# A change to a kernel

A Trainium2 kernel in raw Bass. Each change is traced through the code before it is run; then its result is given, and at the end why.

## The inputs

From the reference program:

~~~python
D_MODEL = 1024
BATCH = 1
SEQ = 2048
DEPTH = 1
DEC_BATCH = 8
DEC_SEQ = 8
PAST_LEN = 4096
PAGE_SIZE = 128
N_MIXERS = 4
W_GRP = D_MODEL // N_MIXERS
D_IN = 9 * W_GRP
LRU_HEADS = 4
LRU_HD = W_GRP // LRU_HEADS
LRU_CONV = 4
LRU_C = 8.0
SCONV_W = 3
S5_CH = 16
S5_GROUPS = W_GRP // S5_CH
S5_STATE = 64
ATT_HEADS = 4
HEAD_DIM = W_GRP // ATT_HEADS
PATTERNS = ((128, 1), (512, 4), (2048, 16))
MAX_WINDOW = 2048
Q_BLK = 128
REL_BUCKETS = 32
REL_MAX_DIST = 2048
N_GROUPS = 4
EXP_PER_GROUP = 8
N_EXPERTS = N_GROUPS * EXP_PER_GROUP
TOP_K = 2
D_EXPERT = 512
MOE_BLK = 128
EPS = 1e-6
NEG = -1e30
kernel_name = 'hybrid_parallel_groups_decode_step'
~~~

The reference program's inputs, by name, type and shape:

~~~text
x_prompt: float32 [1, 2048, 1024]
x_sample: float32 [8, 8, 1024]
c_prompt: float32 [1, 1024]
c_sample: float32 [8, 1024]
state_lru_h: float32 [1, 8, 256]
state_lru_conv: float32 [1, 8, 3, 256]
state_sconv: float32 [1, 8, 2, 256]
state_s5_re: float32 [1, 8, 16, 64]
state_s5_im: float32 [1, 8, 16, 64]
cache_win_k: float32 [1, 8, 2048, 4, 64]
cache_win_v: float32 [1, 8, 2048, 4, 64]
rel_bias: float32 [32, 4]
mod_w: float32 [1, 1024, 6144]
mod_b: float32 [1, 6144]
norm_mix: float32 [1, 1024]
norm_ffn: float32 [1, 1024]
w_in: float32 [1, 1024, 2304]
lru_conv_w: float32 [1, 4, 256]
lru_conv_b: float32 [1, 256]
lru_wa: float32 [1, 4, 64, 64]
lru_ba: float32 [1, 256]
lru_wx: float32 [1, 4, 64, 64]
lru_bx: float32 [1, 256]
lru_lambda: float32 [1, 256]
sconv_w: float32 [1, 3, 256]
s5_log_dt: float32 [1, 16]
s5_a_re: float32 [1, 16, 64]
s5_a_im: float32 [1, 16, 64]
s5_b_re: float32 [1, 16, 64, 16]
s5_b_im: float32 [1, 16, 64, 16]
s5_c_re: float32 [1, 16, 16, 64]
s5_c_im: float32 [1, 16, 16, 64]
s5_d: float32 [1, 256]
s5_glu_w: float32 [1, 256, 512]
s5_glu_b: float32 [1, 512]
q_norm: float32 [1, 64]
k_norm: float32 [1, 64]
out_norm: float32 [1, 1024]
w_out: float32 [1, 1024, 1024]
router_g_w: float32 [1, 1024, 4]
router_g_b: float32 [1, 4]
router_e_w: float32 [1, 1024, 32]
router_e_b: float32 [1, 32]
moe_w_gate: float32 [1, 32, 1024, 512]
moe_w_up: float32 [1, 32, 1024, 512]
moe_w_down: float32 [1, 32, 512, 1024]
~~~

## The kernel

This version passes the check below. Parts that the changes do not touch are left out, as marked.

~~~python
from contextlib import ExitStack
import numpy as np
import concourse.bass as bass
from concourse import mybir
F32 = mybir.dt.float32
I32 = mybir.dt.int32
ALU = mybir.AluOpType
ACT = mybir.ActivationFunctionType
AX = mybir.AxisListType
P = 128
D = 1024
KT = D // P
TP = 2048
NB, NS = 8, 8
# ... lines 15 to 58 left out
SECOND = ["att_exp", "att_max", "att_o", "att_pT", "att_ptA", "att_ptV", "att_pv", "att_s", "dest_ready", "g_mm",
# ... lines 60 to 72 left out
def build(nc, A, O):
    with ExitStack() as ctx:
        sems = {}
        def S(name):
            name = AGAIN.get(name, name)
            if name not in sems:
                sems[name] = ctx.enter_context(nc.semaphore(name))
            return sems[name]
        def linker(eng, name):
            count = [0]
            def link(ins):
                count[0] += 1
                ins.then_inc(S(name), 1)
                eng.wait_ge(S(name), count[0])
            return link
        arena = ctx.enter_context(nc.sbuf_tensor("arena", [P, 53200], F32))
        top = [0]
        def take(n, at=None):
            if at is None:
                at = top[0]
                top[0] += n
            assert at + n <= 53200, (at, n)
            return arena[:, at:at + n]
        bank = [ctx.enter_context(nc.psum_tensor(f"bank{i}", [P, 512], F32)) for i in range(8)]
        ident = take(P)
        ones = take(P)
        jmat = take(P)
        vec = take(NV)
        modT = take(16 * 9).rearrange("p (k b) -> p k b", b=9)
        sc1 = take(8 * 9).rearrange("p (k b) -> p k b", b=9)
        sm = take(400)
# ... lines 104 to 109 stand in the diff
        s5_at = top[0]
        s5p = take(16 * 16).rearrange("p (n g) -> p n g", n=16)
        s5b = take(4 * 256).rearrange("p (n g c) -> p n g c", n=4, g=16)
        pwr = take(9 * 16).rearrange("p (d g) -> p d g", g=16)
        pwi = take(9 * 16).rearrange("p (d g) -> p d g", g=16)
        rot = take(2 * 9 * 16).rearrange("p (r d g) -> p r d g", r=2, g=16)
        ff_at = top[0]
        ff = take(GH * 9 * 16).rearrange("p (g d c) -> p g d c", g=GH, d=9)
        toep = take(GH * P).rearrange("p (g m) -> p g m", g=GH)
        emat_at = top[0]
        emat = take(GH * P).rearrange("p (g m) -> p g m", g=GH)
        emat2 = take(GH * P).rearrange("p (g m) -> p g m", g=GH)
        hfin_at = top[0]
        hfin = take(272)
        hfin_p = hfin[:, 0:16]
        hfin_s = hfin[:, 16:144].rearrange("p (g b) -> p g b", g=16)
        h_at = top[0]
        hT = take(KT * T).rearrange("p (k t) -> p k t", k=KT)
        w_at = top[0]
        wz = take(3 * 1024).rearrange("p (n k m) -> p n k m", n=3, k=KT)
        zst = take(2 * T).rearrange("p (n t) -> p n t", n=2)
        m_at = top[0]
        BW = 2144
        buf = [take(BW) for _ in range(9)]
        m_end = top[0]
        wqkv = take(6144, w_at).rearrange("p (k n) -> p k n", k=KT)
        gain = take(512, w_at + 6144)
        qks = take(3 * 512, emat_at).rearrange("p (n c) -> p n c", n=3)
        v_at = top[0]
        vst = take(2 * 256).rearrange("p (n c) -> p n c", n=2)
        ksq = [take(512, w_at + 6656), take(512, emat_at + 3 * 512)]
        tst = take(512).rearrange("p (n c) -> p n c", n=4)
        kss = take(24).rearrange("p (n h) -> p n h", n=3)
        t1 = take(1024, s5_at).rearrange("p (h k) -> p h k", h=4)
        t2 = take(2048, s5_at + 1024).rearrange("p (h k) -> p h k", h=4)
        tabc = take(3088, s5_at)
        tabs = tabc
        rbx = take(4, s5_at + 3088)
        top[0] = s5_at + 3072
        grow = take(3072).rearrange("p (n d) -> p n d", n=3)
        ts = take(2056, s5_at + 3072)
        mw = take(48).rearrange("p (n h) -> p n h", n=12)
        hsel = take(4)
        so = take(64)
        sst = take(4)
        assert top[0] <= h_at
# ... lines 156 to 162 stand in the diff
        sss = take(1288, kc_at + 5120)
        qb = take(512, kc_at + 6408).rearrange("p (b n m) -> p b n m", b=NB, n=2)
        vc_at = top[0]
        xt = take(2 * 1024).rearrange("p (n d) -> p n d", n=2)
        x1 = take(2 * 1024).rearrange("p (n d) -> p n d", n=2)
        h2 = take(2 * 1024).rearrange("p (n d) -> p n d", n=2)
        h2T = take(2 * 1024).rearrange("p (n k t) -> p n k t", n=2, k=KT)
        vc = take(2 * 2560, vc_at).rearrange("p (n k c) -> p n k c", n=2, k=10)
        vn = take(512, vc_at + 5120).rearrange("p (b c) -> p b c", b=2)
        spp = take(1288, vc_at + 5632)
        sov = take(256, vc_at + 6920)
        spt = take(11 * P).rearrange("p (n m) -> p n m", n=11)
        rw = take(288).rearrange("p (k n) -> p k n", k=KT)
        rb = take(36)
        lgT = take(P)
        fold = take(36)
        osq = take(256)
        nrow = take(1024)
        assert top[0] <= m_at
        top[0] = m_at
# ... lines 183 to 193 left out
        assert top[0] <= 53200
# ... lines 195 to 197 left out
        top[0] = rt_at
# ... lines 199 to 207 left out
        payf = take(NT * 8, top[0] - NT * 8).rearrange("p (i k w) -> p i k w", i=NT, k=2)
# ... lines 209 to 214 left out
        assert top[0] <= kc_at
# ... lines 216 to 223 left out
        top[0] = s5_at
# ... lines 225 to 234 left out
        cur_at = top[0]
# ... lines 236 to 238 left out
        assert top[0] <= h_at
# ... lines 240 to 262 left out
        sk2_d = dram("sk2_d", (4, P, L2))
        sk3_d = dram("sk3_d", (4, NS, L3))
        att_d = dram("att_d", (2, TP, 264))
        smp_d = dram("smp_d", (NB, 4, NS, 64))
        h2_d = dram("h2_d", (T, D))
        tok_d = dram("tok_d", (P * NBLK, 4), I32)
        tok_v = tok_d.rearrange("(p b) w -> p b w", p=P)
        def zc(i, *cs):
            return [("z", i, c) for c in (cs or range(5))]
        def tile(i):
            return ([("qkv", i)] if i < NT else []) + ([("qkn", i - 1)] if 1 <= i <= NT else []) + ([("qkt", i - 2)] if i >= 2 else [])
        SCHEDULE = [("mod",), ("norm1",), *(("z", i, c) for c in range(3) for i in range(2)), ("modp", 0),
                    *(("z", i, c) for c in range(3, 5) for i in range(2)), ("s5par",), *zc(2), ("modp", 1), ("s5tab", 0), *zc(3),
                    ("s5prep", 0), *zc(4, 0, 1), ("s5a", 0, 0), *zc(4, 2), ("s5a", 0, 1), *zc(4, 3), ("s5a", 0, 2),
                    *zc(4, 4), *zc(5, 0), ("s5a", 0, 3), *zc(5, 1, 2), ("s5b", 0), *zc(5, 3, 4), *zc(6, 0), ("s5c", 0), ("s5tab", 1),
                    *zc(6, 1, 2, 3, 4), *zc(7, 0), ("s5prep", 1), *zc(7, 1, 2, 3), ("s5a", 1, 0), *zc(7, 4), *zc(8, 0), ("s5a", 1, 1),
                    *zc(8, 1), ("s5a", 1, 2), *zc(8, 2), ("s5a", 1, 3), *zc(8, 3, 4), ("s5b", 1), *zc(9, 0, 1, 2), ("s5c", 1),
                    *zc(9, 3, 4), *zc(10, 0, 1, 2), ("gluy",), *zc(10, 3, 4), ("tabl",), ("glu", 0), *zc(11, 0, 1), ("wq",), *zc(11, 2, 3, 4), ("glu", 1),
                    ("gluo",), ("sqC",), *tile(0), *tile(1), ("tab",), ("outC",), ("Ac", 0), *tile(2), ("outCn",), ("A", 0), ("Aw", 0), ("Ac", 1),
# ... lines 282 to 288 stand in the diff
                k0 = max(n - 1, 0)
                BLOCKS.append((0, c, n, k0, range(k0, n + 1)))
            for r in range(4):
                BLOCKS.append((1, c, r, c, range(4 * r, 4 * r + c + 1)))
        NU = 4 * len(BLOCKS)
        def unit(u):
            pair = [("au", u), ("au", u + 1)] if u % 2 == 0 else []
# ... lines 296 to 302 stand in the diff
            if hf < 2:
                for f, first in (("sS", 5), ("sV", 18)):
                    for p in range(2):
                        if 0 <= n - first - 6 * p < 3:
                            out.append((f, 2 * hf + p, n - first - 6 * p))
                if n == 13:
                    out += [("sB", hf), ("sE", hf)]
                if 15 <= n < 18:
                    out.append(("sT", hf, n - 15))
            return out
        def tiles(i, j):
            out = [[("pe", i - 1, 1), ("x", i - 1), ("m1", i + 1)],
                   [("m2", i + 1), ("l", i - 2), ("mx", i + 1), ("xt", i)],
                   [("m3", i + 1)],
                   [("n3", i - 1), ("l2", i - 2)],
                   [("pe", i, 0), ("ma", i + 2), ("st", i - 1)],
                   [("mo", i + 1)],
                   [("t", i - 1, 0)],
                   [("t", i - 1, 1)]][j]
# ... lines 322 to 396 left out
        def keys(rr, n, block):
# ... lines 398 to 402 left out
        def att_rows(block):
            ps, c, b, k, vt = BLOCKS[block]
            if ps:
                return att_d[1, 4 * QB * c:4 * QB * (c + 1)].rearrange("(m r) x -> r m x", r=4)[b]
            return att_d[0, QB * b:QB * b + QB]
# ... lines 408 to 422 left out
        def _(sp):
# ... lines 424 to 500 left out
            def bar(step, n):
# ... lines 502 to 509 left out
            def tabl(step):
                sp.wait_ge(S("s5_y"), 2)
                sp.wait_ge(S("s5_fin"), 2)
                sp.dma_start(tabc[0:33], A["tabc"]).then_inc(S("ld_tab"), 16)
                sp.dma_start(rbx[0:33], A["rbx"]).then_inc(S("ld_tab"), 16)
            def tab(step, n):
                if n == 0:
                    sp.wait_ge(S("tab_done"), 1)
                    sp.dma_start(tab_d, tabs[64:68]).then_inc(S("st_tab"), 16)
                if n == 1:
                    sp.wait_ge(S("st_tab"), 16)
                    for h in range(4):
                        row = tab_d[h:h + 1]
                        sp.dma_start(sk1_d[h], row[:, 0:L1].broadcast_to([P, L1])).then_inc(S("st_skew"), 16)
                        sp.dma_start(sk2_d[h], row[:, L1:L1 + L2].broadcast_to([P, L2])).then_inc(S("st_skew"), 16)
                        sp.dma_start(sk3_d[h], row[:, L1 + L2:].broadcast_to([8, L3])).then_inc(S("st_skew"), 16)
                if n == 2:
                    sp.wait_ge(S("st_skew"), 16 * 12)
                    for h in range(4):
# ... lines 529 to 534 stand in the diff
                        sp.dma_start(t1raw[:, h, :], bass.AP(tensor=sk1_d.tensor, offset=h * P * L1 + 127, ap=[[L1 - 1, P], [1, 256]])).then_inc(S("ld_t1"), 16)
                sp.wait_ge(S("st_qkT"), 32 * min(4 * c + 4, NT - 1) + 16 * (c == 4))
                sp.dma_start(qkT[:, 0:2, t0:t0 + w], qkT_d[0:2, :, t0:t0 + w].rearrange("n p t -> p n t")).then_inc(S(f"ld_q{c}"), 16)
                if c == 4:
                    sp.dma_start(kT_s, qkT_d[2:4, :, t0:t0 + w].rearrange("n p t -> p n t")).then_inc(S(f"ld_q{c}"), 16)
                if c < 4:
                    for q in range(2):
                        sp.wait_ge(S(f"st_v{q}"), 16 * (2 * c + 2))
                    v = O["v"][t0:t0 + w]
                    sp.dma_start(kT[:, 0:2 * TP].rearrange("p (c m) -> p c m", c=8)[:, :, QB * c:QB * c + QB],
                                 kT_d[:, :, QB * c:QB * c + QB]).then_inc(S(f"ld_q{c}"), 16)
                    for r in range(4):
                        sp.dma_start(v1[BK * r:BK * r + BK, 4 * c:4 * c + 4], v.rearrange("(b m r) c -> r m b c", m=BK, r=4)[r]).then_inc(S(f"ld_q{c}"), 16)
                    sp.dma_start(v2.rearrange("p (r n) c -> p r n c", n=4)[:, :, c], v.rearrange("(p r) c -> p r c", r=4)).then_inc(S(f"ld_q{c}"), 16)
            def att_out(step, u):
# ... lines 550 to 556 stand in the diff
            def row_att(step, i):
                t0 = i * P
# ... lines 559 to 566 stand in the diff
                    sp.wait_ge(S("st_smp"), 32)
                    for b in range(NB):
                        sp.dma_start(od[8 * b:8 * b + 8, i % 2].rearrange("p (h c) -> p h c", h=4),
                                     smp_d[b].rearrange("h s c -> s h c")).then_inc(S("ld_od"), 16)
            def row_in(step, i):
                r, t0 = rows(i), i * P
                if i >= 2:
                    sp.wait_ge(S("prj_mm"), 2 * (i - 1))
                sp.dma_start(mixl[:, i % 2, :, 0:r], mix_d[:, :, t0:t0 + r].rearrange("k p t -> p k t")).then_inc(S(f"ld_mix{i % 2}"), 16)
            def row_x(step, i):
                r, t0 = rows(i), i * P
                if i < 2:
                    sp.wait_ge(S("smp_o"), 2)
                else:
                    sp.wait_ge(S("x1_ready"), i - 1)
                sp.dma_start(xt[0:r, i % 2], A["x"][t0:t0 + r]).then_inc(S(f"ld_xt{i % 2}"), 16)
            def sample_rows(out, c, done):
                rows_of = mod_d[1:9, c * D:(c + 1) * D]
                sp.dma_start(out, rows_of.unsqueeze(1).broadcast_to([NB, NS, D])).then_inc(S(done), 16)
# ... lines 586 to 633 left out
            run({"mod": mod, "modp": modp, "z": z, "wq": wq, "qkv": qkv, "qkt": qkt, "tabl": tabl, "tabs": tab, "ldq": ldq, "bar": bar,
# ... lines 635 to 637 left out
        def _(pool):
# ... lines 639 to 726 left out
                pool.wait_ge(S("st_y5"), 16 * 2 * CL)
                for j in range(2):
                    pool.dma_start(buf[j][:, 0:T], y5_d[j]).then_inc(S("ld_glu"), 16)
            def out(step):
                row = {"outAn": 0, "outBn": 2, "outCn": 4}[step[0]]
                pool.wait_ge(S("out_normed"), OUTN[step[0][:-1]])
                for j in range(2):
                    pool.dma_start(mix_d[row + j], buf[OUTS[step[0][3]][j]][:, 0:T]).then_inc(S("st_mixd"), 16)
            def bar(step, n):
                if n == 1:
                    pool.wait_ge(S("st_mix"), 16 * 16)
                    pool.wait_ge(S("st_mixd"), 16 * 6)
                barrier(pool)(step, n)
            def smp(step):
                def keys(b):
                    if b >= 2:
                        pool.wait_ge(S("smp_s"), b - 1)
                    pool.dma_start(kc[:, b % 2], A["kc"][b]).then_inc(S(f"ld_kc{b % 2}"), 16)
# ... lines 745 to 750 stand in the diff
                    for b in range(4):
                        for h in range(4):
                            p0 = 32 * b + 8 * h
                            pool.dma_start(ts[p0:p0 + 8, :], bass.AP(tensor=sk3_d.tensor, offset=h * 8 * L3 + 7,
                                                                     ap=[[L3 - 1, 8], [1, 2056]])).then_inc(S("ld_ts"), 16)
                    pool.dma_start(hsel, A["hsel"]).then_inc(S("ld_ts"), 16)
# ... lines 757 to 763 stand in the diff
                pool.dma_start(rb[0:1], A["rb"]).then_inc(S("ld_wo"), 16)
                link(pool.memset(lgT, 0.0))
                link(pool.memset(lgT[96:P], 1.0))
                link(pool.tensor_copy(fold[0:HB], ident[0:HB, 0:36]))
                link(pool.tensor_copy(fold[HB:P], ident[HB:P, HB:HB + 36]))
                pool.sem_inc(S("fold_ready"), 1)
                pool.wait_ge(S("fold_ready"), 1)
                pool.dma_start(fold[HB + 36:HB + 37], A["rb"]).then_inc(S("ld_wo"), 16)
                pool.dma_start(nrow, A["nffn"].broadcast_to([P, D])).then_inc(S("ld_rows"), 16)
                values(6)
                values(7)
                pool.wait_ge(S("smp_exp"), 2)
                pool.dma_start(wo, A["w_out"]).then_inc(S("ld_wo"), 16)
                for q, c in enumerate((2, 4, 3)):
                    pool.dma_start(grow[:, q], mod_d[0:1, c * D:(c + 1) * D].broadcast_to([P, D])).then_inc(S("ld_rows"), 16)
            def rinit(step):
                pool.wait_ge(S("att_pT"), NU)
                pool.wait_ge(S("att_pv"), NU)
# ... lines 782 to 859 left out
            run({"gluo": gluo, "Ac": conv, "Aw": decay, "As": scan, "B": sconv, "outA": outA, "s5prep": s5prep, "s5c": s5_out, "gluy": gluy, "outAn": out, "outBn": out, "outCn": out,
                 "bar": bar, "smp": smp, "rinit": rinit, "sc": scatter, "moe": moe})
        @block.scalar
        def _(act):
# ... lines 864 to 868 left out
            def s5par(step):
                act.wait_ge(S("ld_s5"), 32)
                link(act.activation(s5p[:, 3], s5p[:, 2], ACT.Exp))
                act.sem_inc(S("s5_step"), 1)
                act.wait_ge(S("s5_ang"), 1)
                link(act.activation(s5p[:, 6], s5p[:, 4], ACT.Exp))
                link(act.activation(s5p[:, 13], s5p[:, 4], ACT.Exp, scale=float(CL)))
                link(act.activation(sm[:, 4:6], sm[:, 2:4], ACT.Exp))
# ... lines 877 to 879 left out
            def norm1(step):
# ... lines 881 to 888 left out
                def rstd(*cs):
                    for c in cs:
                        t0, w = CHUNKS[c]
                        act.wait_ge(S("norm1_mm"), c + 1)
                        link(act.activation(rst1[:, t0:t0 + w], bank[SUMB[c]][:, 0:w], ACT.Ln, bias=eps_c, scale=1.0 / D))
                    t = slice(CHUNKS[cs[0]][0], CHUNKS[cs[-1]][0] + CHUNKS[cs[-1]][1])
                    link(act.activation(rst1[:, t], rst1[:, t], ACT.Exp, scale=-0.5))
                    act.sem_inc(S("norm1_rstd"), len(cs))
                def affine(c):
# ... lines 898 to 900 left out
                    for k in range(AFK):
                        link(act.activation(hT[:, k, t0:t0 + w], hT[:, k, t0:t0 + w], ACT.Identity,
                                            bias=modT[:, k, 0:1], scale=1.0))
# ... lines 904 to 943 left out
            def lru(step, j):
# ... lines 945 to 947 left out
                for q, (dst, b) in enumerate(((buf[3], "ba"), (buf[0], "bx"))):
                    for c, (t0, w) in enumerate(CHUNKS):
                        n = base[step] + 5 * q + c
                        act.wait_ge(S("mx_full"), n + 1)
                        link(act.activation(dst[:, t0:t0 + w], mx(n)[:, 0:w], ACT.Sigmoid, bias=V(b, j)))
                        act.sem_inc(S(f"mx_free{n % RB}"), 1)
            def decay(step, j):
                act.wait_ge(S("mixer_done"), done_before("Aw", j))
                link(act.activation(buf[2][:, 0:T], buf[3][:, 0:T], ACT.Exp, scale=sm[:, 14 + j:15 + j]))
                link(act.activation(buf[3][:, 0:T], buf[3][:, 0:T], ACT.Tanh, scale=sm[:, 8 + j:9 + j]))
                link(act.activation(buf[1][:, 0:T], buf[3][:, 0:T], ACT.Sqrt, scale=-1.0))
# ... lines 959 to 975 left out
            def glu(step, h):
                for m in (2 * h, 2 * h + 1):
                    for c, (t0, w) in enumerate(CHUNKS):
                        n = base[step] + 5 * (m % 2) + c
                        act.wait_ge(S("mx_full"), n + 1)
                        link(act.activation(buf[m][:, t0:t0 + w], mx(n)[:, 0:w],
                                            ACT.Identity if m < 2 else ACT.Sigmoid, bias=V("glu_b", m)))
# ... lines 983 to 991 left out
            def out(step):
                act.wait_ge(S("mixer_done"), done_before(step[0]))
                for c, (t0, w) in enumerate(CHUNKS):
                    n = base[step] + c
                    act.wait_ge(S("mx_full"), n + 1)
                    link(act.activation(buf[2][:, t0:t0 + w], mx(n)[:, 0:w], ACT.Ln, bias=eps_c, scale=1.0 / W))
                    act.sem_inc(S(f"mx_free{n % RB}"), 1)
                link(act.activation(buf[2][:, 0:T], buf[2][:, 0:T], ACT.Exp, scale=-0.5))
# ... lines 1000 to 1012 left out
            def qkn(step, i):
                r = rows(i)
                act.wait_ge(S("qk_ss"), i + 1)
                link(act.activation(kss[0:r, i % 3], kss[0:r, i % 3], ACT.Ln, bias=eps_c[0:r], scale=1.0 / 64))
                link(act.activation(kss[0:r, i % 3], kss[0:r, i % 3], ACT.Exp, scale=-0.5))
                act.sem_inc(S("qk_sqrt"), 1)
            def bias_order(step):
# ... lines 1020 to 1022 left out
                act.sem_inc(S("t1_ready"), 1)
# ... lines 1024 to 1032 left out
                                  mx(n)[:, 256:512].rearrange("p (n m r) -> p n r m", n=2, r=4)))
                else:
                    link(act.copy(tst[:, :, 0:r], mx(n).rearrange("p (n t) -> p n t", n=4)[:, :, 0:r]))
                act.sem_inc(S(f"mx_free{n % RB}"), 1)
                act.sem_inc(S("qkT_ready"), 1)
            def bar(step, n):
                if n == 1:
                    for q in range(2):
                        act.wait_ge(S(f"st_v{q}"), 16 * (9 - q))
                barrier(act)(step, n)
                act.preload_act_table_set("natural_log_exp_and_others")
            def tab(step):
                for c in range(7):
                    w = min(512, L1 + L2 + L3 - 512 * c)
                    n = base[step] + c
                    act.wait_ge(S("mx_full"), n + 1)
                    link(act.copy(tabs[64:68, 512 * c:512 * c + w], mx(n)[0:4, 0:w]))
                    act.sem_inc(S(f"mx_free{n % RB}"), 1)
                act.sem_inc(S("tab_done"), 1)
# ... lines 1052 to 1059 stand in the diff
                    w = 128 * len(BLOCKS[u // 4][4])
                    act.wait_ge(S("att_pT"), u + 1)
                    if u >= 4:
                        act.wait_ge(S("att_pv"), u - 3)
                    link(act.copy(pt[:, u % 4, 0:w], bank[2 + u % 2][:, 0:w]))
                    act.sem_inc(S("att_ptA"), 1)
            def smp_exp(step, hf):
                act.wait_ge(S("smp_max"), hf + 1)
                link(act.activation(spp, sss, ACT.Exp, bias=sst[:, 1:2], accum_out=sst[:, 2:3]))
                act.sem_inc(S("smp_exp"), 1)
            def smp_turned(step, hf, q):
                act.wait_ge(S("smp_pT"), 3 * hf + q + 1)
                w = 4 if q < 2 else 2
                link(act.copy(spt[:, 4 * q:4 * q + w], bank[5 + q][:, 0:P * w].rearrange("p (n m) -> p n m", m=P)))
                if q == 2:
                    link(act.copy(spt[0:8, 10], bank[7][0:8, 2 * P:3 * P]))
                act.sem_inc(S("smp_pt"), 1)
            def mrg_exp(step, i):
                if i < NT - 1:
                    act.wait_ge(S("mrg_d"), i + 1)
                    link(act.activation(mw[:, 4:6], mw[:, 2:4], ACT.Exp))
                    act.sem_inc(S("mrg_e"), 1)
            def mrg_rstd(step, i):
                r = rows(i)
                act.wait_ge(S("mrg_ss"), i + 1)
                link(act.activation(mw[0:r, 9, 0:1], mw[0:r, 9, 0:1], ACT.Ln, bias=eps_c[0:r], scale=1.0 / W))
                link(act.activation(mw[0:r, 9, 0:1], mw[0:r, 9, 0:1], ACT.Exp, scale=-0.5))
                act.sem_inc(S("mrg_rstd"), 1)
            def mrg_turned(step, i):
# ... lines 1089 to 1092 left out
                for k in range(2):
                    link(act.activation(odt[:, i % 2, k, 0:r], bank[7][:, k * P:k * P + r], ACT.Copy, scale=V("out_norm", 6 + k)))
# ... lines 1095 to 1102 left out
            def x1_squares(step, i):
# ... lines 1104 to 1108 left out
                link(act.activation(h2[0:r, i % 2], x1[0:r, i % 2], ACT.Square, accum_out=mw[0:r, 10, 0:1]))
                link(act.activation(mw[0:r, 10, 0:1], mw[0:r, 10, 0:1], ACT.Ln, bias=eps_c[0:r], scale=1.0 / D))
                link(act.activation(mw[0:r, 11, 0:1], mw[0:r, 10, 0:1], ACT.Exp, scale=-0.5))
# ... lines 1112 to 1133 left out
            def gate_exp(step, b):
                n = len(batch(b))
                act.wait_ge(S("rt_oh"), b + 1)
                link(act.activation(gx[:, 0:n], gx[:, 0:n], ACT.Exp))
                link(act.activation(dif[:, 0:n], dif[:, 0:n], ACT.Exp))
# ... lines 1139 to 1148 left out
            def moe(step):
# ... lines 1150 to 1175 left out
                def scale(n, s):
# ... lines 1177 to 1179 left out
                    act.activation(fac, g2p, ACT.Identity, bias=curf[:, s, 1:2], scale=curf[:, s, 0:1]).then_inc(S("fac_ready"), 1)
                def body(it):
                    last = isinstance(it, int) and it == LAST
                    for s in range(2):
# ... lines 1184 to 1188 left out
                        scale(n, s)
# ... lines 1190 to 1195 left out
            run({"mod": mod, "s5par": s5par, "norm1": norm1, "z": z, "A": lru, "Aw": decay, "s5c": s5_out, "gluy": gluy,
                 "glu": glu, "sqA": out_sq, "sqB": out_sq, "sqC": out_sq, "outA": out, "outB": out, "outC": out, "qkv": qkv, "qkn": qkn,
                 "t1p": bias_order, "qkt": qkt, "bar": bar, "tab": tab, "au": att_exp, "at": att_turned, "sE": smp_exp, "sT": smp_turned,
# ... lines 1199 to 1201 left out
        def _(dve):
# ... lines 1203 to 1360 left out
                dve.sem_inc(S("hs_ready"), 1)
# ... lines 1362 to 1545 left out
                link(dve.tensor_reduce(s, ksq[i % 2][0:r].rearrange("p (h e) -> p h e", e=64), AX.X, ALU.add))
                dve.sem_inc(S("qk_ss"), 1)
            def qkn(step, i):
                r = rows(i)
                s = kss[0:r, i % 3]
                dve.wait_ge(S("qk_sqrt"), i + 1)
                if i >= 3:
                    dve.wait_ge(S(f"st_k{i % 3}"), 16 * (i // 3))
                    dve.wait_ge(S("qkT_ready"), i - 2)
                q = qks[0:r, i % 3]
                link(TT(q.rearrange("p (h e) -> p h e", e=64), bank[i % 3][0:r].rearrange("p (h e) -> p h e", e=64),
                        bc(s, 64), ALU.mult))
                link(TT(q, q, gain[0:r], ALU.mult))
                dve.sem_inc(S("qk_ready"), 1)
            def att_max(step, u):
                ps = BLOCKS[u // 4][0]
                w = 128 * len(BLOCKS[u // 4][4])
                tab = (t2 if ps else t1)[:, u % 4]
# ... lines 1564 to 1575 stand in the diff
            def att_turned(step, u):
                if u % 2 == 0:
                    w = 128 * len(BLOCKS[u // 4][4])
                    dve.wait_ge(S("att_pT"), u + 1)
                    if u >= 4:
                        dve.wait_ge(S("att_pv"), u - 3)
                    link(dve.tensor_copy(pt[:, u % 4, 0:w], bank[2 + u % 2][:, 0:w]))
                    dve.sem_inc(S("att_ptV"), 1)
            def att_out(step, u):
# ... lines 1585 to 1591 stand in the diff
                link(dve.memset(qb, 0.0))
                for hp in range(2):
                    for hx in range(2):
                        rr = slice(64 * hx, 64 * hx + 64)
                        link(dve.tensor_copy(qb[rr, :, hp, 8 * (2 * hp + hx):8 * (2 * hp + hx) + 8],
                                             qkT[rr, hp, TP:T].rearrange("p (b s) -> p b s", b=NB)))
                dve.sem_inc(S("qb_ready"), 1)
            def smp_max(step, hf):
                dve.wait_ge(S("ld_ts"), 16 * 17)
                tb = ts[:, 0:2048].rearrange("p (m r) -> p r m", r=16)
                dve.wait_ge(S("smp_s"), 4 * hf + 4)
                if hf:
                    dve.wait_ge(S("smp_exp"), 1)
                for q in range(2):
                    link(TT(sss[:, 512 * q:512 * q + 512].rearrange("p (r m) -> p r m", r=4),
                            bank[5 + q][:, :].rearrange("p (r m) -> p r m", r=4), tb[:, 4 * q:4 * q + 4, :], ALU.add))
                link(TT(sss[:, 1024:1280].rearrange("p (r m) -> p r m", r=8),
                        bank[7][:, 0:256].rearrange("p (r m) -> p r m", r=8), tb[:, 8:16, 96:128], ALU.add))
                link(TT(sss[:, 1280:1288], bank[7][:, 256:264], ts[:, 2048:2056], ALU.add))
# ... lines 1611 to 1639 left out
            def mrg_sum(step, i):
# ... lines 1641 to 1661 left out
                link(dve.tensor_tensor_reduce(out=osq[0:r], in0=o, in1=o, scale=1.0, scalar=0.0, op0=ALU.mult, op1=ALU.add, accum_out=ss))
# ... lines 1663 to 1858 left out
            run({"modp": modp, "s5par": s5par, "norm1": norm1, "Ac": conv, "Ap": lru, "As": scan, "B": sconv, "s5tab": s5tab,
                 "s5prep": s5prep, "s5a": s5_in, "s5b": s5_turn, "gluy": gluy, "gluo": gluo, "outAn": out, "outBn": out, "outCn": out,
                 "qkv": qkv, "qkn": qkn, "bar": barrier(dve),
                 "au": att_max, "at": att_turned, "ao": att_out, "qb": sample_queries, "sB": smp_max, "so": smp_out, "growv": grows,
# ... lines 1863 to 1865 left out
        def _(pe):
            mm = pe.matmul
            def mod_mm(p):
                for h in range(2):
                    pe.wait_ge(S(f"ld_modw{2 * p + h}"), 16)
                for k in range(KT):
                    for h in range(2):
                        ins = mm(bank[7 - 2 * p][64 * h:64 * h + 9, :], cS[:, k, :], modw[:, 2 * p + h, k, :], start=(k == 0), stop=(k == KT - 1),
# ... lines 1874 to 1880 left out
            def modp(step, p):
# ... lines 1882 to 1885 left out
                for k in range(KT):
                    for h in range(4):
                        ins = mm(bank[7][32 * h:32 * h + 9, :], cS[:, k, :], modw[:, h, k, :], start=(k == 0), stop=(k == KT - 1),
                                 tile_position=(0, 32 * h))
                ins.then_inc(S("modp_mm"), 1)
            def sums(c):
# ... lines 1892 to 1895 left out
                mm(bank[SUMB[c]][:, 0:w], ones, ssum[:, c % 2, 0:w], start=True, stop=True).then_inc(S("norm1_mm"), 1)
# ... lines 1897 to 1906 left out
            def z(step, i, c):
# ... lines 1908 to 1919 left out
                for k in range(KT):
                    ins = mm(bank[n % 2][:, 0:w], wz[:, i % 3, k, :], hT[:, k, t0:t0 + w], start=(k == 0), stop=(k == KT - 1))
# ... lines 1922 to 1926 left out
            def lru(step, j):
                pe.wait_ge(S("lru_y"), j + 1)
                pe.wait_ge(S("ld_gatew"), 16)
                for q in range(2):
                    for c, (t0, w) in enumerate(CHUNKS):
                        n = base[step] + 5 * q + c
                        mx_take(pe, n)
                        mm(mx(n)[:, 0:w], gatew[:, 2 * q + j, :], buf[4 * (j + 1)][:, t0:t0 + w], start=True, stop=True).then_inc(S("mx_full"), 1)
            def s5prep(step, j):
# ... lines 1936 to 1938 left out
                for q in range(GH):
                    if q % 4 == 0:
                        mx_take(pe, b0 + q // 4)
                    ins = mm(mx(b0 + q // 4)[0:16, (q % 4) * P:(q % 4 + 1) * P], s5b[:, 0, GH * j + q, :],
# ... lines 1943 to 1953 left out
            def s5_in(step, j, h):
# ... lines 1955 to 1958 left out
                for m in range(2):
                    for q, e in enumerate((emat, emat2)):
                        n = base[step] + 2 * m + q
                        mx_take(pe, n)
                        mm(mx(n)[:, 0:NC], e[:, 2 * h + m, :], ub[:, 2 * h + m, :], start=True, stop=True).then_inc(S("mx_full"), 1)
            def s5_turn(step, j):
# ... lines 1965 to 1967 left out
                for q in range(4):
                    n = base[step] + q
                    mx_take(pe, n)
                    mm(mx(n), jmat, gg[:, 2 * q:2 * q + 2, :], start=True, stop=True).then_inc(S("mx_full"), 1)
                n = base[step] + 4
                mx_take(pe, n)
                mm(mx(n)[:, 0:64], jmat, hb[:, :, NCP:NC], start=True, stop=True).then_inc(S("mx_full"), 1)
            def s5_out(step, j):
# ... lines 1976 to 1979 left out
                for g in range(GH):
                    n = base[step] + g
                    mx_take(pe, n)
                    mm(mx(n)[:, 0:NC], toep[:, g, :], ub[:, g, :], start=True, stop=False)
                    mm(mx(n)[:, 0:NC], ff[:, g, 1:CL + 1, :], hb[:, g, :], start=False, stop=True).then_inc(S("mx_full"), 1)
            def glu(step, h):
# ... lines 1986 to 1989 left out
                for m in (2 * h, 2 * h + 1):
                    for c, (t0, w) in enumerate(CHUNKS):
                        n = base[step] + 5 * (m % 2) + c
                        mx_take(pe, n)
                        for k in range(2):
                            ins = mm(mx(n)[:, 0:w], gw[:, k, m * P:(m + 1) * P], buf[4 + k][:, t0:t0 + w], start=(k == 0), stop=(k == 1))
                        ins.then_inc(S("mx_full"), 1)
            def out(step):
                pe.wait_ge(S("out_sq"), OUTN[step[0]])
                for c, (t0, w) in enumerate(CHUNKS):
                    n = base[step] + c
                    mx_take(pe, n)
                    for j in range(2):
                        ins = mm(mx(n)[:, 0:w], ones, buf[SQRS[step[0][3]][j]][:, t0:t0 + w], start=(j == 0), stop=(j == 1))
                    ins.then_inc(S("mx_full"), 1)
            def qkv(step, i):
# ... lines 2006 to 2011 left out
                if i == NT - 1:
                    pe.wait_ge(S("v_free"), i)
                    for k in range(KT):
                        mm(bank[i % 3][LOW], hT[:, k, t0:t0 + r], wqkv[:, k, 0:512], start=(k == 0), stop=(k == KT - 1), tile_position=(0, 0))
                        ins = mm(bank[7][HIGH, 0:256], hT[:, k, t0:t0 + r], wqkv[:, k, 512:768], start=(k == 0), stop=(k == KT - 1),
# ... lines 2017 to 2019 left out
                for k in range(KT):
                    mm(bank[i % 3][0:r], hT[:, k, t0:t0 + r], wqkv[:, k, 0:512], start=(k == 0), stop=(k == KT - 1))
                if i >= 1:
                    pe.wait_ge(S("v_free"), i)
                for k in range(KT):
                    ins = mm(bank[7][0:r, 0:256], hT[:, k, t0:t0 + r], wqkv[:, k, 512:768], start=(k == 0), stop=(k == KT - 1))
# ... lines 2026 to 2034 left out
            def tab(step):
                pe.wait_ge(S("ld_tab"), 32)
                for c in range(7):
# ... lines 2038 to 2040 left out
                    mm(mx(n)[0:4, 0:w], rbx[0:33], tabc[0:33, 512 * c:512 * c + w], start=True, stop=True).then_inc(S("mx_full"), 1)
            def att_scores(step, u):
                ps, c, b, k, vt = BLOCKS[u // 4]
                h = u % 4
                rr = slice(64 * (h % 2), 64 * (h % 2) + 64)
                if u % 32 == 0:
                    pe.wait_ge(S(f"ld_q{c}"), 16 * 7)
                if u >= 2:
                    pe.wait_ge(S("att_max"), u - 1)
                mm(bank[u % 2][:, 0:128 * len(vt)], queries(rr, h // 2, u // 4), keys(rr, h // 2, u // 4), start=True, stop=True).then_inc(S("att_s"), 1)
            def att_turn(step, u):
                vt = BLOCKS[u // 4][4]
                pe.wait_ge(S("att_exp"), u + 1)
                if u >= 2:
                    pe.wait_ge(S("att_ptA" if u % 2 else "att_ptV"), u // 2)
                for c in range(len(vt)):
                    ins = pe.transpose(bank[2 + u % 2][:, c * P:(c + 1) * P], ssb[:, u % 4, c * P:(c + 1) * P], ident)
                ins.then_inc(S("att_pT"), 1)
            def att_pv(step, u):
                ps, n, q, k, vt = BLOCKS[u // 4]
                h, bk = u % 4, u // 4
                v = v2 if ps else v1
                pe.wait_ge(S("att_ptA" if u % 2 else "att_ptV"), u // 2 + 1)
                if h == 0 and bk:
                    pe.wait_ge(S("att_o"), bk)
                for c, t in enumerate(vt):
                    ins = mm(bank[4][:, 64 * h:64 * h + 64], pt[:, u % 4, c * P:(c + 1) * P], v[:, t, 64 * h:64 * h + 64],
                             start=(c == 0), stop=(c == len(vt) - 1))
                ins.then_inc(S("att_pv"), 1)
            def smp_scores(step, pair, c):
                hf, p = divmod(pair, 2)
                two = [(b, slice(32 * (b % 4), 32 * (b % 4) + 32)) for b in (2 * pair, 2 * pair + 1)]
                if c == 0:
                    for b, rr in two:
                        pe.wait_ge(S(f"ld_kc{b % 2}"), 16 * (b // 2 + 1))
                    pe.wait_ge(S("qb_ready"), 1)
                if hf and p == 0:
                    pe.wait_ge(S("smp_pt"), 3)
                    if c == 2:
                        pe.wait_ge(S("smp_o"), 1)
                c0, w = ((0, 512), (512, 512), (1024, 256))[c]
                for hp in range(2):
                    for b, rr in two:
                        mm(bank[5 + c][rr, 0:w], qb[:, b, hp, :], kc[:, b % 2, hp, c0:c0 + w], start=(hp == 0), stop=(hp == 1),
                           tile_position=(0, rr.start))
                if c == 2:
                    for hp in range(2):
                        for b, rr in two:
                            ins = mm(bank[7][rr, 256:264], qb[:, b, hp, :], kT_s[:, hp, 8 * b:8 * b + 8],
# ... lines 2090 to 2099 left out
            def smp_pv(step, pair, part):
# ... lines 2101 to 2106 left out
                for c in range(*VPART[part]):
                    for b, rr in two:
                        if c < 10:
                            mm(bank[7][rr, 0:256], spt[:, c, rr], vc[:, b % 2, c, :], start=(c == 0), stop=False, tile_position=(0, rr.start))
                        else:
                            mm(bank[7][rr, 0:256], spt[0:8, 10, rr], vn[0:8, b % 2], start=False, stop=True,
# ... lines 2113 to 2123 left out
            def own_prj(i, part):
# ... lines 2125 to 2129 left out
                for k in (2 * part, 2 * part + 1):
                    l = mixl[:, i % 2, k, LOW] if k < 6 else odt[:, i % 2, k - 6, LOW]
                    one = mm(bank[5][LOW], l, wo[:, k, 0:512], start=(k == 0), stop=(k == KT - 1), tile_position=(0, 0))
                    two = mm(bank[6][HIGH], l, wo[:, k, 512:1024], start=(k == 0), stop=(k == KT - 1), tile_position=(0, HB))
# ... lines 2134 to 2136 left out
            def prj(step, i, q, part):
# ... lines 2138 to 2151 left out
                for k in (2 * part, 2 * part + 1):
                    l = mixl[:, i % 2, k, 0:r] if k < 6 else odt[:, i % 2, k - 6, 0:r]
                    ins = mm(bank[5 + q][0:r], l, wo[:, k, 512 * q:512 * q + 512], start=(k == 0), stop=(k == KT - 1))
# ... lines 2155 to 2164 left out
            def logits(step, i):
# ... lines 2166 to 2168 left out
                if i < NT - 1:
                    for k in range(4):
                        for q in range(2):
                            ins = mm(bank[7][HB * q:HB * q + 36, 0:P], rw[:, 4 * q + k, :], h2T[:, i % 2, 4 * q + k, :],
# ... lines 2173 to 2175 left out
                for k in range(KT):
                    mm(bank[7][0:r, 0:36], h2T[:, i % 2, k, 0:r], rw[:, k, :], start=(k == 0), stop=False)
                mm(bank[7][0:r, 0:36], ones[0:1, 0:r], rb[0:1, :], start=False, stop=True).then_inc(S("b7_full"), 1)
            def logits_out(step, i):
                pe.wait_ge(S("b7_free"), B7[step])
                mm(bank[7][:, 0:36], lgT[0:HB + 37], fold[0:HB + 37], start=True, stop=True).then_inc(S("b7_full"), 1)
            def ranks(step, b):
# ... lines 2183 to 2187 left out
                mm(bank[7][:, 0:32 * n], tri, mf, start=True, stop=True)
                mm(bank[7][:, P:P + 32 * n], ones, mf, start=True, stop=True).then_inc(S("b7_full"), 1)
# ... lines 2190 to 2193 left out
            def moe(step):
# ... lines 2195 to 2222 left out
                def up(n, s, w, full):
# ... lines 2224 to 2230 left out
                    if full:
                        for bk, m, name in ((2, wg, "g_mm"), (3, wu, "u_mm")):
                            for k in range(KT):
                                ins = mm(bank[bk][:, :], xgT[:, s, k, :], m[w][:, k, :], start=(k == 0), stop=(k == KT - 1))
                            ins.then_inc(S(name), 1)
                        return
                    for k in range(KT):
                        gate = mm(bank[2][HIGH, :], xgT[:, s, k, LOW], wg[w][:, k, :], start=(k == 0), stop=(k == KT - 1), tile_position=(0, HB))
                        rise = mm(bank[3][LOW, :], xgT[:, s, k, LOW], wu[w][:, k, :], start=(k == 0), stop=(k == KT - 1), tile_position=(0, 0))
# ... lines 2240 to 2249 left out
                def down(n, s, w, full):
# ... lines 2251 to 2256 left out
                    if full:
                        for h in range(2):
                            for k in range(4):
                                ins = mm(bank[4 + h][:, :], hhT[:, k, :], wd[w][:, k, 512 * h:512 * h + 512], start=(k == 0), stop=(k == 3))
                    else:
                        for k in range(4):
                            mm(bank[4][LOW, :], hhT[:, k, LOW], wd[w][:, k, 0:512], start=(k == 0), stop=(k == 3), tile_position=(0, 0))
                            ins = mm(bank[5][HIGH, :], hhT[:, k, LOW], wd[w][:, k, 512:1024], start=(k == 0), stop=(k == 3), tile_position=(0, HB))
# ... lines 2265 to 2279 left out
            run({"modp": modp, "norm1": norm1, "z": z, "A": lru, "s5prep": s5prep, "s5a": s5_in, "s5b": s5_turn, "s5c": s5_out,
                 "glu": glu, "outA": out, "outB": out, "outC": out, "qkv": qkv, "qkt": qkt, "bar": barrier(pe),
# ... lines 2282 to 2386 left out
~~~

## The check

Each version is built for the chip and then run in the instruction-level simulator with its race detector on. The run must end, and the outputs must be finite and agree with the reference within bounds. A version can fail by a data race, a semaphore race, a deadlock, NaN or inf, wrong values, a read of memory that it has not written, or a refusal by the build. The simulator fills memory that was never written with NaN and refuses most reads of bytes that still belong to an earlier tile.

## Change 1, to the kernel above

~~~diff
--- before.py
+++ after.py
@@ -104,6 +104,7 @@
         def V(name, i=None):
             a, w = VCOLS[name]
             return vec[:, a:a + w] if i is None else vec[:, a + i:a + i + 1]
+        gatew_at = top[0]
         gatew = take(4 * P).rearrange("p (n m) -> p n m", n=4)
         lg = take(NT * 36).rearrange("p (i n) -> p i n", i=NT)
         zero = lg.rearrange("p i n -> p (i n)")[:, 0:512]
@@ -156,7 +157,8 @@
         top[0] = h_at
         ssb = take(2048).rearrange("p (n k) -> p n k", n=4)
         pt = take(2048).rearrange("p (n k) -> p n k", n=4)
-        ost = take(2 * 264).rearrange("p (n h c) -> p n h c", n=2, h=4)
+        ost = [take(264), take(264), take(264, gatew_at)]
+        ost = [o.rearrange("p (h c) -> p h c", h=4) for o in ost]
         kc_at = top[0]
         wo = take(8192).rearrange("p (k n) -> p k n", k=KT)
         kc = take(2 * 2560, kc_at).rearrange("p (n h k) -> p n h k", n=2, h=2)
@@ -282,7 +284,7 @@
                     *tile(3), ("tabs", 0), ("Ap", 0), ("As", 0), *tile(4), *tile(5), ("A", 1), ("Aw", 1), *tile(6), ("tabs", 1), ("Ap", 1), ("As", 1), *tile(7),
                     ("sqA",), ("B", 0), *tile(8), ("outA",), ("outAn",), *tile(9), ("tabs", 2), ("B", 1), *tile(10), ("sqB",), *tile(11), ("outB",),
                     ("outBn",), *tile(12), *tile(13), ("ldq", 0), *tile(14), ("ldq", 1), ("t1p",), *tile(15), ("ldq", 2), *tile(16), *tile(17), *tile(18),
-                    ("bar", 1), ("ldq", 4), ("ldq", 3), ("smp",)]
+                    ("bar", 1), ("ldq", 4), ("smp",)]
         BLOCKS = []
         for c in range(4):
             for n in range(4 * c, 4 * c + 4):
@@ -296,7 +298,7 @@
             return [(f, n) for f, n in [("ao", u - 3), *pair, ("at", u - 1), ("ap", u - 2)] if 0 <= n < NU]
         VPART = ((0, 4), (4, 8), (8, 11))
         def sample(u):
-            out = [("qb",)] if u == 4 else []
+            out = [("qb",)] if u == 4 else [("ldq", 3)] if u == 28 else []
             if u in (28, 56):
                 out.append(("so", u // 28 - 1))
             hf, n = divmod(u, 28)
@@ -529,6 +531,8 @@
                         sp.dma_start(t2[:, h, :], bass.AP(tensor=sk2_d.tensor, offset=h * P * L2 + 127, ap=[[L2 - 1, P], [1, 512]])).then_inc(S("ld_t1"), 16)
             def ldq(step, c):
                 t0, w = CHUNKS[c]
+                if c == 3:
+                    sp.wait_ge(S("t1_ready"), 1)
                 if c == 0:
                     sp.wait_ge(S("st_mixd"), 16 * 6)
                     for h in range(4):
@@ -550,7 +554,7 @@
                 if u % 4 == 3:
                     bk = u // 4
                     sp.wait_ge(S("att_o"), bk + 1)
-                    sp.dma_start(att_rows(bk), ost[:, bk % 2].rearrange("p h c -> p (h c)")).then_inc(S(f"st_att{bk % 2}"), 16)
+                    sp.dma_start(att_rows(bk), ost[bk % 3].rearrange("p h c -> p (h c)")).then_inc(S(f"st_att{bk % 3}"), 16)
             def smp_out(step, hf):
                 sp.wait_ge(S("smp_o"), hf + 1)
                 sp.dma_start(smp_d[4 * hf:4 * hf + 4].rearrange("b h s c -> (b h s) c"), so).then_inc(S("st_smp"), 16)
@@ -559,8 +563,8 @@
                 if i >= 2:
                     sp.wait_ge(S("mrg_o"), i - 1)
                 if i < NT - 1:
-                    for q in range(2):
-                        sp.wait_ge(S(f"st_att{q}"), 64 * (i // 4 + 1))
+                    for q in range(3):
+                        sp.wait_ge(S(f"st_att{q}"), 16 * len(range(q, 8 * (i // 4 + 1), 3)))
                     sp.dma_start(ma[:, i % 2].rearrange("p q h c -> p q (h c)"),
                                  att_d[:, t0:t0 + P].rearrange("q t c -> t q c")).then_inc(S(f"ld_ma{i % 2}"), 16)
                 else:
@@ -745,6 +749,8 @@
                 def values(b):
                     if b >= 2:
                         pool.wait_ge(S("smp_pv"), b - 1)
+                    else:
+                        pool.wait_ge(S("att_o"), 2 + b)
                     pool.dma_start(vc[:, b % 2], A["vc"][b]).then_inc(S(f"ld_vc{b % 2}"), 16)
                     pool.dma_start(vn[0:8, b % 2], O["v"][TP + 8 * b:TP + 8 * b + 8]).then_inc(S(f"ld_vc{b % 2}"), 16)
                 def tables():
@@ -757,7 +763,7 @@
                 keys(0)
                 keys(1)
                 tables()
-                for f, b in ((values, 0), (values, 1), (keys, 2), (keys, 3), (keys, 4), (keys, 5), (values, 2), (values, 3),
+                for f, b in ((keys, 2), (keys, 3), (values, 0), (values, 1), (keys, 4), (keys, 5), (values, 2), (values, 3),
                              (values, 4), (values, 5), (keys, 6), (keys, 7)):
                     f(b)
                 pool.dma_start(rw, A["rw"]).then_inc(S("ld_wo"), 16)
@@ -1052,8 +1058,8 @@
             def att_exp(step, u):
                 w = 128 * len(BLOCKS[u // 4][4])
                 act.wait_ge(S("att_max"), u + 1)
-                link(act.activation(ssb[:, u % 4, 0:w], ssb[:, u % 4, 0:w], ACT.Exp, bias=ost[:, (u // 4) % 2, u % 4, 64:65], scale=-1.0,
-                                    accum_out=ost[:, (u // 4) % 2, u % 4, 65:66]))
+                link(act.activation(ssb[:, u % 4, 0:w], ssb[:, u % 4, 0:w], ACT.Exp, bias=ost[(u // 4) % 3][:, u % 4, 64:65], scale=-1.0,
+                                    accum_out=ost[(u // 4) % 3][:, u % 4, 65:66]))
                 act.sem_inc(S("att_exp"), 1)
             def att_turned(step, u):
                 if u % 2:
@@ -1564,12 +1570,12 @@
                 if u == 0:
                     dve.wait_ge(S("ld_t1"), 16 * 8)
                     dve.wait_ge(S("t1_ready"), 1)
-                if u % 4 == 0 and u >= 8:
-                    dve.wait_ge(S(f"st_att{(u // 4) % 2}"), 16 * (u // 8))
+                if u % 4 == 0 and u >= 12:
+                    dve.wait_ge(S(f"st_att{(u // 4) % 3}"), 16 * (u // 12))
                 if u >= 4:
                     dve.wait_ge(S("att_pT"), u - 3)
                 dve.wait_ge(S("att_s"), u + 1)
-                m = ost[:, (u // 4) % 2, u % 4, 64:65]
+                m = ost[(u // 4) % 3][:, u % 4, 64:65]
                 link(dve.tensor_tensor_reduce(out=ssb[:, u % 4, 0:w], in0=bank[u % 2][:, 0:w], in1=tab[:, tab.shape[1] - w:],
                                               scale=-1.0, scalar=3e38, op0=ALU.add, op1=ALU.min, accum_out=m))
                 dve.sem_inc(S("att_max"), 1)
@@ -1585,7 +1591,7 @@
                 if u % 4 == 3:
                     bk = u // 4
                     dve.wait_ge(S("att_pv"), u + 1)
-                    link(dve.tensor_copy(ost[:, bk % 2, :, 0:64], bank[4][:, 0:256].rearrange("p (h c) -> p h c", h=4)))
+                    link(dve.tensor_copy(ost[bk % 3][:, :, 0:64], bank[4][:, 0:256].rearrange("p (h c) -> p h c", h=4)))
                     dve.sem_inc(S("att_o"), 1)
             def sample_queries(step):
                 dve.wait_ge(S("ld_q4"), 32)
~~~

### Trace

1. The hunks, in order.
- `gatew_at` records the arena offset of `gatew` (512 words).
- `ost` becomes three slots of 264 words: two at the old place, the third over `gatew`.
- `("ldq", 3)` leaves the end of `SCHEDULE` and is issued in `sample(u)` at `u == 28`.
- `ldq` for `c == 3` gains a wait on `t1_ready`.
- SP `att_out` reads `ost[bk % 3]` and increments `st_att{bk % 3}`; `st_att2` is a new name.
- `row_att` waits on three `st_att` semaphores with new counts.
- Pool `values(0)` and `values(1)` gain a wait on `att_o`; `keys(2)` and `keys(3)` move ahead of them.
- ACT `att_exp`, DVE `att_max` and DVE `att_out` index `ost` modulo 3; the slot-reuse wait changes.

2. Layout. `take(264), take(264)` advances `top` by 528, as `take(2 * 264)` did, so `kc_at` is unchanged. `take(264, gatew_at)` passes `at`, leaves `top` alone, and 264 fits in 512, so `lg` is not touched. Each slot has shape [128, 4, 66]; `ost[k][:, u % 4, 64:65]` is the same [128, 1] fp32 SBUF operand as before. No engine or memory of an operand changes.

3. Is `gatew` dead when slot 2 is first written? The printed reader is PE `lru`, `gatew[:, 2 * q + j, :]`, at steps `("A", 0)` and `("A", 1)`; its load is awaited by `pe.wait_ge(S("ld_gatew"), 16)`. The first write to slot 2 is the DVE `accum_out=m` at `u = 8`, behind `dve.wait_ge(S("att_s"), u + 1)`. That increment sits on a later matmul, and the Trainium skill, TensorE: Matmul & The Clock Gate, states that matmuls start and end in program order. `("bar", 1)` also stands between the two. The overwrite is ordered.

4. Is slot 2 written in full before the store reads it? Columns 0:64 of each head come from DVE `att_out`, column 64 from `att_max`, column 65 from the `accum_out` of `att_exp`: 4 × 66 = 264. The store waits for `att_o >= bk + 1`, which follows `att_pv`, `att_ptA/V`, `att_pT` and `att_exp` of unit `4 bk + 3`; ACT links each activation, so the earlier heads are done too. No stale `gatew` word reaches `att_d`.

5. Slot reuse. There are 32 blocks, `NU = 128`. Block `bk` reuses the slot of `bk - 3`. At `u = 12`: `st_att0 >= 16`, store 0. At `u = 16`: `st_att1 >= 16 * (16 // 12) = 16`, store 1. At `u = 20`: `st_att2 >= 16`, store 2. At `u = 60` (block 15, slot 0): 80, stores 0, 3, 6, 9, 12. At `u = 124` (block 31, slot 1): 160, stores 1, 4, ..., 28, ten of them. The count is always every earlier store of that slot. The next store on that semaphore needs `att_o >= bk + 1`, which DVE raises after this wait, so one DMA is in flight per semaphore and the wait lands on a full count. ACT's write to column 65 follows `att_max >= u + 1`, hence the same wait.

6. `row_att` counts. For `i // 4 = 0`, blocks 0 to 7: slots hold {0, 3, 6}, {1, 4, 7}, {2, 5}, and `len(range(q, 8, 3))` gives 3, 3, 2, so 48, 48, 32. For 16 blocks: 6, 5, 5. For 24: 8, 8, 8. For 32: 11, 11, 10, total 32. Could a later store fill a count early? Store `bk + 3` is issued only after DVE saw store `bk` complete (step 5), so a multiple of 16 always means whole stores. The builder call for `st_att2` adds one semaphore through `S`; the total cannot be formed from the printed lines, and the `AGAIN` table is left out.

7. The later `("ldq", 3)`. Its consumer is PE at `u = 96`: `pe.wait_ge(S("ld_q3"), 16 * 7)`. It issues q, kT, four v1 loads and v2, seven DMAs, 112. SP reaches it at `u = 28`, after stores that wait on `att_o` values raised by units below 28, so no cycle with unit 96 forms. Its own waits, `st_qkT`, `st_v` and `t1_ready >= 1`, concern steps before `("bar", 1)`; `("t1p",)` raises `t1_ready` there. Its destinations are chunk 3 only: `qkT[:, 0:2, t0:t0 + w]`, kT columns `QB * 3` onward in each of 8 groups, `v1` tiles 12 to 15, `v2` tiles 3, 7, 11, 15. At `u = 28` block 7 runs with `c = 0`: `vt = range(4 * r, 4 * r + c + 1)` reaches tile `4 r + 3` only for `c = 3`, and the local blocks reach `v1` tile 12 first at block 24. The bodies of `keys` and `queries` are left out. The printed reads of blocks 0 to 23 miss these bytes, and SP steps placed after it lose no ordering, since it increments only `ld_q3`.

8. Pool order and deadlock. New order: keys 0, 1, tables, keys 2, 3, values 0, 1, keys 4. `smp_scores` runs at `n = 5, 6, 7` for pair 0 and `11, 12, 13` for pair 1; `smp_pv` at `18..20` and `24..26`. `keys(2)` waits `smp_s >= 1` and `keys(3)` waits `smp_s >= 2`; pair 0 needs only `ld_kc0/1 >= 16` and `qb_ready`, all supplied earlier on Pool or at `u = 4` on DVE. The `smp_s` increments are left out; `smp_max` waits for `4 * hf + 4`, which fits one per batch. `values(0)` waits `att_o >= 2`: `("ao", 7)` is placed in unit 10. `values(1)` waits `att_o >= 3`: `("ao", 11)` in unit 14. Does unit 14 depend on anything behind `values(1)` on Pool? PE passes pair 1 at 11 to 13 with `ld_kc >= 32` from keys 2 and 3, now issued ahead. DVE `smp_max` at `n == 13` needs `ld_ts >= 272` from `tables()` and `smp_s >= 4`, both ahead. The values are first needed at unit 18. With the old order `values(1)` would have held keys 2 until unit 14 while PE needed them at 11; the swap removes that cycle.

9. Semaphore counts after the swap. `ld_kc0` receives keys 0, 2, 4, 6 in the same order, keys 2, 4 and 6 gated by `smp_s`; `ld_vc0` and `ld_vc1` likewise keep their sequence. `vc` and `kc` occupy `vc_at` and `kc_at`, disjoint. `keys(4)` now follows `att_o >= 3` and is needed at unit 33. `att_o` counts by ones from DVE alone; it stands in `SECOND`, whose handling is left out, and SP and PE wait on it under the same name.

10. Weighing. No certain fault appears: layout is unchanged, the modulo-3 counts match at first, middle and last trips, and the new Pool waits form no cycle. The riskiest new access is the DVE write into `ost[2]` over `gatew` at `u = 8`, closed by `dve.wait_ge(S("att_s"), u + 1)` and `("bar", 1)`. Residual risk lies in omitted lines: the naming of `st_att2` and the layout under the later chunk-3 load. The version is expected to pass.

Verdict before the run: it passes the check (chance of passing: 80 in 100).

### Result

The version passed the check. It also gave the right result on a Trainium2 chip.

## Why change 1 passed

A near version failed with a data race:

~~~text
PsumBankConflict: PSUM bank conflict (core 0): PE WRITE(bank4) and the earlier DVE READ(bank4) both use PSUM bank 4, partitions 0-31, and nothing orders them: the earlier instruction is DVE instruction #749 and engine PE is only synchronized with DVE instructions through #748.
Prior Instruction I-7282 : DVE TensorCopy wait:S[ld_modw0]>=4 out=[dt.float32@arena_set+12729:[[53200, 128], [66, 4], [1, 64]]] in=[dt.float32@bank4_set:[[512, 128], [1, 256]]]  update:S[dve_own]++1
[cut]
~~~

From that version to this one:

~~~diff
--- before.py
+++ after.py
@@ -1592,5 +1592,5 @@
                     bk = u // 4
                     dve.wait_ge(S("att_pv"), u + 1)
-                    link(dve.tensor_copy(ost[bk % 3][:, :, 0:64], bank[4][:, 256 * (bk % 2):256 * (bk % 2) + 256].rearrange("p (h c) -> p h c", h=4)))
+                    link(dve.tensor_copy(ost[bk % 3][:, :, 0:64], bank[4][:, 0:256].rearrange("p (h c) -> p h c", h=4)))
                     dve.sem_inc(S("att_o"), 1)
             def sample_queries(step):
@@ -2068,8 +2068,8 @@
                 v = v2 if ps else v1
                 pe.wait_ge(S("att_ptA" if u % 2 else "att_ptV"), u // 2 + 1)
-                if h == 0 and bk >= 2:
-                    pe.wait_ge(S("att_o"), bk - 1)
+                if h == 0 and bk:
+                    pe.wait_ge(S("att_o"), bk)
                 for c, t in enumerate(vt):
-                    ins = mm(bank[4][:, 256 * (bk % 2) + 64 * h:256 * (bk % 2) + 64 * h + 64], pt[:, u % 4, c * P:(c + 1) * P], v[:, t, 64 * h:64 * h + 64],
+                    ins = mm(bank[4][:, 64 * h:64 * h + 64], pt[:, u % 4, c * P:(c + 1) * P], v[:, t, 64 * h:64 * h + 64],
                              start=(c == 0), stop=(c == len(vt) - 1))
                 ins.then_inc(S("att_pv"), 1)
~~~

The rewritten DVE `att_out` copy still reads `bank[4][:, 0:256]`, and PE `att_pv` writes bank 4 for the next block. The line that keeps them apart is `if h == 0 and bk: pe.wait_ge(S("att_o"), bk)`: `att_o` reaches `bk` only after the linked copy of block `bk - 1` has completed.

The near version alternated halves, `256 * (bk % 2)`, and waited only from `bk >= 2` for `bk - 1`. Block 1 then wrote columns 256:512 with no wait on the copy of block 0 from columns 0:256. The message names that pairing: a PE write of bank4 against the DVE TensorCopy I-7282 reading 256 columns from offset 0, 66-word rows out; likely blocks 0 and 1, which the message does not number. The rule comes from the Trainium skill, PSUM — Partial Sum Buffer: two engines in one bank and quadrant collide even at disjoint columns, so the guard goes by bank, not by address. The message agrees.

Among the new accesses, slot reuse is held by `16 * (u // 12)` on `st_att{(u // 4) % 3}` (160 at `u = 124`, ten stores), and the write over `gatew` follows `att_s` and `("bar", 1)`.

The trace in hindsight. Steps 5, 6 and 8 decided it: the counts 16, 80, 160, the splits 3/3/2 to 11/11/10, and units 10 and 14 for `att_o` recount as stated. The trace never tested the bank 4 read in the rewritten `att_out` copy against PE's next write; `pe.wait_ge(S("att_o"), bk)` closes it, and step 9 only noted that PE waits on that name. Steps 6, 7, 8 and 9 rested on left-out lines: `AGAIN`, `keys` and `queries`, the `smp_s` increments, `SECOND`. The pass settles the naming of `st_att2` and the layout under the later chunk-3 load. The deadlock claimed for the old Pool order is not run.

To carry over. When a change deepens the buffering around a PSUM evacuation, check that the next matmul group into that bank and quadrant is still ordered after the immediately preceding copy out of it, as here by the wait on `att_o`; alternating column halves of one bank does not replace that wait.
